# A change to a kernel

A Trainium2 kernel in raw Bass. Each change is traced through the code before it is run; then its result is given, and at the end why.

## The inputs

From the reference program:

~~~python
D_MODEL = 1024
BATCH = 1
SEQ = 512
DEPTH = 2
GRID_W = 64
CTX_LEN = 256
HEAD_DIM = 64
N_Q_HEADS = 8
N_KV_HEADS = 2
Q_GROUP = N_Q_HEADS // N_KV_HEADS
ATTN_W = N_Q_HEADS * HEAD_DIM
KV_W = N_KV_HEADS * HEAD_DIM
POOL_WINDOWS = (2, 4, 8, 16)
N_POOL_GROUPS = len(POOL_WINDOWS)
POOL_W = D_MODEL // 2
POOL_GROUP_W = POOL_W // N_POOL_GROUPS
CONV_W = D_MODEL // 2
CONV_K = 31
N_BRANCHES = 3
Q_END = ATTN_W
K_END = Q_END + KV_W
V_END = K_END + KV_W
P_END = V_END + POOL_W
C_END = P_END + 2 * CONV_W
IN_W = C_END + N_BRANCHES * D_MODEL
D_FF = -(-8 * D_MODEL // (3 * 256)) * 256
Q_BLOCK = 128
ROPE_THETA = 10000.0
EPS = 1e-6
kernel_name = 'hybrid_gqa_pool_conformer_prefix_dit'
_drawn_inputs = setup_inputs
def setup_inputs(seed: int = 0) -> dict:
    key = jax.random.key(seed)
    ks = jax.random.split(key, 32)
    f32 = jnp.float32
    D = D_MODEL
    def nrm(k, shape, scale):
        return jax.random.normal(k, shape, f32) * scale
    return {
        'x': nrm(ks[0], (BATCH, SEQ, D), 1.0),
        'c': nrm(ks[1], (BATCH, D), 1.0),
        'ctx': nrm(ks[2], (BATCH, CTX_LEN, D), 1.0),
        'c_ctx': nrm(ks[3], (D,), 1.0),
        'w_ada': nrm(ks[4], (DEPTH, D, 6 * D), 0.5 * D ** -0.5),
        'b_ada': nrm(ks[5], (DEPTH, 6 * D), 0.01),
        'g_pre1': 1.0 + nrm(ks[6], (DEPTH, D), 0.05),
        'g_post1': 1.0 + nrm(ks[7], (DEPTH, D), 0.05),
        'g_pre2': 1.0 + nrm(ks[8], (DEPTH, D), 0.05),
        'g_post2': 1.0 + nrm(ks[9], (DEPTH, D), 0.05),
        'w_in': nrm(ks[10], (DEPTH, D, IN_W), D ** -0.5),
        'q_norm': 1.0 + nrm(ks[11], (DEPTH, HEAD_DIM), 0.05),
        'k_norm': 1.0 + nrm(ks[12], (DEPTH, HEAD_DIM), 0.05),
        'w_attn_o': nrm(ks[13], (DEPTH, ATTN_W, D), ATTN_W ** -0.5),
        'pool_w': nrm(ks[14], (DEPTH, N_POOL_GROUPS, POOL_GROUP_W, POOL_GROUP_W), POOL_GROUP_W ** -0.5),
        'pool_scale': 1.0 + nrm(ks[15], (DEPTH, POOL_W), 0.05),
        'w_pool_o': nrm(ks[16], (DEPTH, POOL_W, D), POOL_W ** -0.5),
        'conv_dw': nrm(ks[17], (DEPTH, CONV_K, CONV_W), CONV_K ** -0.5),
        'conv_b': nrm(ks[18], (DEPTH, CONV_W), 0.01),
        'conv_ln_g': 1.0 + nrm(ks[19], (DEPTH, CONV_W), 0.05),
        'conv_ln_b': nrm(ks[20], (DEPTH, CONV_W), 0.01),
        'w_conv_o': nrm(ks[21], (DEPTH, CONV_W, D), CONV_W ** -0.5),
        'w_out': nrm(ks[22], (DEPTH, D, D), D ** -0.5),
        'w_ffn_in': nrm(ks[23], (DEPTH, D, 2 * D_FF), D ** -0.5),
        'w_ffn_out': nrm(ks[24], (DEPTH, D_FF, D), D_FF ** -0.5),
    }
def setup_inputs(seed=0):
    import zlib
    import numpy as np
    out = dict(_drawn_inputs(seed))
    spreads = {}
    factors = {'ctx': 4.27,
     'b_ada': 2.752,
     'g_post1': 2.727,
     'g_post2': 2.798,
     'q_norm': 8.0,
     'k_norm': 8.0,
     'pool_scale': 3.311,
     'conv_b': 8.0,
     'conv_ln_g': 4.166,
     'conv_ln_b': 28.013}
    for name, (base, spread) in spreads.items():
        noise = np.random.default_rng([zlib.crc32(name.encode()), seed]).standard_normal(out[name].shape)
        drawn = base * np.exp(spread * noise) if base else spread * noise
        out[name] = __import__('jax').numpy.asarray(drawn.astype(out[name].dtype))
    for name, factor in factors.items():
        out[name] = (out[name] * factor).astype(out[name].dtype)
    return out
~~~

## The kernel

This version passes the check below. Parts that the changes do not touch are left out, as marked.

~~~python
from contextlib import ExitStack
import numpy as np
import concourse.bass as bass
from concourse import mybir
F32 = mybir.dt.float32
F32R = mybir.dt.float32r
ACT = mybir.ActivationFunctionType
ALU = mybir.AluOpType
AX = mybir.AxisListType
P = 128
D = 1024
KT = D // P
CTX, LAT = 256, 512
T = CTX + LAT
LAYERS = 2
# ... lines 16 to 26 left out
RING = 4
RAW = 2
ADA = 48
S_KV, S_Q, S_CONV, S_P0, S_POOL, S_P2, S_OUT, S_FF = 0, 4, 8, 16, 32, 56, 72, 80
# ... lines 31 to 36 left out
SLABS = _s
# ... lines 38 to 43 left out
K_ORDER = ((0, 1, 2, 3, 4, 5, 6, 7), (0, 4, 1, 5, 2, 6, 3, 7))
# ... lines 45 to 80 left out
def build(nc, io, known):
    noted = {}
    class Tally:
        def __init__(self, name):
            self.name, self.sem, self.n = name, ctx.enter_context(nc.semaphore(name)), 0
            tallies[name] = self
        def up(self, *name):
            self.n += 1
            if name:
                assert name not in noted, name
                noted[name] = (self.name, self.n)
            return self.sem, 1
        def ago(self, back=0):
            return self.sem, max(self.n - back, 1)
    tallies = {}
    def seen(*name):
        if name not in known:
            assert not known, name
            return tallies["rounded"].sem, 1
        tally, value = known[name]
        return tallies[tally].sem, value
    ctx = ExitStack()
    with ctx:
        def sb(name, shape, dt=F32):
            return ctx.enter_context(nc.sbuf_tensor(name, [P] + shape, dt))
# ... lines 106 to 142 left out
        hh, hl, fh, fl, pad4, y_tmp = overlay(
# ... lines 144 to 148 left out
        raw = sb("w_raw", [RAW, KT * P])
        wh, wl = sb("w_h", [RING, KT * P], F32R), sb("w_l", [RING, KT * P], F32R)
# ... lines 151 to 156 left out
        mod = sb("mod", [LAYERS, ADA, 2])
        gain = sb("gain", [LAYERS, 4, KT, 2])
# ... lines 159 to 165 left out
        ps = ctx.enter_context(nc.psum_tensor("ps", [P, 8, 512], F32))
        psf = ps[:].rearrange("p b n -> p (b n)")
        A = [psf[:, 0:1024], psf[:, 1024:2048]]
        B = psf[:, 2048:3072]
# ... lines 170 to 172 left out
        def token_sum(kind, c, n):
            c += (2048 if kind in ("post1", "post2", "conv") else 3584 if kind in ("gsq", "xgy") else
                  512 if kind == "pre1" else 3072)
# ... lines 176 to 179 left out
        def sem(name):
            return ctx.enter_context(nc.semaphore(name))
        w_loaded = [sem(f"w_loaded{k}") for k in range(RAW)]
        ada_loaded = [sem(f"ada_loaded{k}") for k in range(2)]
        ada_first_loaded = [sem(f"ada_first_loaded{k}") for k in range(ADA_SLOTS)]
        c_loaded, const_loaded, tables_loaded, x_stored, x_spilled, x_back, out_stored = (
            sem(n) for n in ("c_loaded", "const_loaded", "tables_loaded", "x_stored", "x_spilled", "x_back", "out_stored"))
        inverse_stored, inverse_loaded = sem("inverse_stored"), sem("inverse_loaded")
        x_loaded = [sem(f"x_loaded{k}") for k in range(KT)]
        rounded, split, used = Tally("rounded"), sem("split"), sem("used")
# ... lines 190 to 193 left out
        act_hi = Tally("act_hi")
        act_out = Tally("act_out")
        dve_tmp = Tally("dve_tmp")
# ... lines 197 to 200 left out
        def lo_of(ly):
            return 0 if ly == 0 else CTX
        def chunks(lo):
            return ([(0, CTX, 1)] if lo == 0 else []) + [(CTX, T, 0)]
        def at(w, c0, c1):
            return w[:, 256 + c0:256 + c1]
        def units(ly):
            out, b = [], 0
            for h in range(HEADS):
                for q0, nq, nk in ([(CTX, 2, T), (CTX + 2 * P, 2, T)] + ([(0, 1, CTX)] if ly == 0 else [])):
# ... lines 211 to 232 left out
        def key_value_pieces():
            return ([(at(A[1], 0, CTX), 0, CTX, True, False), (at(A[1], CTX, T), CTX, T, True, True)],
                    [(psf[:, 1024:1024 + CTX], 0, CTX, False, True), (at(A[0], CTX, T), CTX, T, True, True)])
        def product_pieces():
            return ((CTX, T, psf[:, 0:LAT]), (0, CTX, psf[:, 2048 + T:2048 + T + CTX]))
        def value_steps(us):
            todo, out = [], {}
            for u in range(3, len(us) + 3):
                if us[u - 3][3] == us[u - 3][4] - 1:
                    parts = 1 if us[u - 3][2] == CTX else 2
# ... lines 243 to 248 left out
        def q_tiles(unit):
            return 2 if unit[2] == CTX else 1
# ... lines 251 to 260 left out
        def turned(unit, half):
            n = KT // 2 - 1 if q_tiles(unit) == 1 else CTX // P
            return psf[:, 2048 + LAT * half:2048 + LAT * half + n * P]
        def key_rows(ap, unit, half):
            h, q0, nk, q, nq, b = unit
            if q_tiles(unit) == 2:
                return ap[:, 0:CTX // P, half * P:(half + 1) * P]
            return ap[:, 3 * half:3 * half + 3, q * P:(q + 1) * P]
        def group_columns(ap, g):
            return ap.rearrange("p (k c) -> p k c", c=P)[:, :, HD * g:HD * (g + 1)]
        def by_key(ap):
            return ap.rearrange("p (k q) -> p k q", q=P)
        def low_half(b):
            return t1[0:HD, 2 * P * (b % 2):2 * P * (b % 2 + 1)]
# ... lines 275 to 280 stand in the diff
            n = T - lo_of(ly)
            c = {"post1": 2048, "post2": 2048, "pre1": 3072, "pre2": 3072 if ly else 2048}[st]
            return psf[:, c:c + n]
        def product(ly):
            c = 2048 + T - lo_of(ly)
            return psf[:, c:c + T - lo_of(ly)]
        block = ctx.enter_context(nc.Block())
        @block.sync
        def _(sp):
            total = LAYERS * SLABS
            def spread_inverse_sums(ly):
                lo = lo_of(ly)
                for j in range(BR):
                    sp.wait_ge(*seen("inverse", ly, j))
# ... lines 295 to 304 left out
            def load(s, blocks):
                if s == SLABS + RING + RAW:
# ... lines 307 to 309 left out
                if s % SLABS == S_CONV + 2 + RING:
                    spread_inverse_sums(s // SLABS)
                if s >= RAW:
                    sp.wait_ge(split, s - RAW + 1)
                sp.dma_start(raw[:, s % RAW, 0:blocks * P], io["w"][s][:, 0:blocks * P]).then_inc(
                    w_loaded[s % RAW], 16)
# ... lines 316 to 319 left out
            def load_run(a, b):
                for s in range(a, b):
                    load(s, slab_blocks(s % SLABS))
# ... lines 323 to 331 left out
            for n in range(2, ADA_START):
                if n == ADA_SLOTS:
                    load_run(2, RING)
                load_first(n)
            sp.dma_start(const[:, C_BLK:NC], io["const"][:, C_BLK:NC]).then_inc(tables_loaded, 16)
            at_s = RING
            for k, slab in ADA_STEPS.values():
                stop = min(slab + RING + 1, total)
                load_run(at_s, stop)
                at_s = stop
                load_ada(k)
                load_ada(k + 1)
            load_run(at_s, total)
        @block.gpsimd
        def _(pool):
            def split_run(a, b):
                for s in range(a, b):
                    n = P * slab_blocks(s % SLABS)
                    pool.wait_ge(rounded.sem, s + 1)
                    nc.gpsimd.tensor_tensor(wl[:, s % RING, 0:n], raw[:, s % RAW, 0:n], wh[:, s % RING, 0:n],
                                            ALU.subtract).then_inc(split, 1)
# ... lines 353 to 362 left out
            def add_x(ly, st, lo, k):
# ... lines 364 to 367 left out
                nc.gpsimd.tensor_tensor(x[:, k, lo:T], x_old[:, k, lo:T], acc[:, k, lo:T], ALU.add).then_inc(
                    *pool_norm.up("x", ly, st, k))
            def ff_lows():
                pool.wait_ge(*seen("stat", 0, "pre2"))
                pool.wait_ge(*seen("fh", "shift"))
                nc.gpsimd.tensor_tensor(fl[:, :, 0:2], mod[:, 0, 3 * KT:4 * KT, :], fh[:, :, 0:2],
                                        ALU.subtract).then_inc(*pool_norm.up("fl", "shift"))
                for k in range(KT):
                    pool.wait_ge(*seen("fh", k))
                    pool.wait_ge(*seen("ft", k))
                    nc.gpsimd.tensor_tensor(fl[:, k, 2:2 + T], ns[:, k, :], fh[:, k, 2:2 + T],
                                            ALU.subtract).then_inc(*pool_norm.up("fl", k))
            def lows(ly, st, lo, tiles=range(KT)):
                for k in tiles:
                    pool.wait_ge(*seen("hh", ly, st, k))
                    pool.wait_ge(*seen("tb", ly, st, k))
                    nc.gpsimd.tensor_tensor(hl[:, k, lo:T], scaled_tile(k)[:, lo:T], hh[:, k, lo:T],
                                            ALU.subtract).then_inc(*pool_norm.up("hl", ly, st, k))
            split_run(0, 2)
            lows(0, "pre1", 0, range(2))
            split_run(2, RING)
            lows(0, "pre1", 0, range(2, 6))
            split_run(RING, RING + 1)
            lows(0, "pre1", 0, range(6, KT))
            at_s = RING + 1
            for ly in range(LAYERS):
                lo = lo_of(ly)
                split_run(at_s, ly * SLABS + S_CONV + 1 + RING)
                at_s = ly * SLABS + S_CONV + 1 + RING
# ... lines 397 to 402 left out
                for j in range(KT):
                    stop = ly * SLABS + S_OUT + j + RING
                    split_run(at_s, stop)
                    at_s = stop
# ... lines 407 to 409 left out
                    ff_lows()
                else:
                    for k in pool_adds:
                        add_x(1, "post1", lo, k)
                    lows(1, "pre2", lo, K_ORDER[1])
                if ly == 0:
                    for j in range(KT):
                        stop = FF_OUT[2] + j + RING
                        split_run(at_s, stop)
                        at_s = stop
                        if j < KT - 1:
                            x_times(ly, "post2", lo, j)
                    split_run(at_s, SLABS + RING)
                    at_s = SLABS + RING
# ... lines 424 to 429 stand in the diff
                        add_x(ly, "post2", lo, k)
        @block.tensor
        def _(pe):
            last_use = {}
            def take(w, *name):
                if w in last_use:
                    pe.wait_ge(*seen("free", *last_use[w]))
                last_use[w] = name
            def gemm(out, slabs, xh, xl, cols, k_ready=None, first=0, within={}):
                kt = 0
                n_k = sum(nb for _, nb in slabs)
                for s, nb in slabs:
                    pe.wait_ge(split, s + 1)
                    for b in range(nb):
                        if k_ready is not None:
                            pe.wait_ge(*k_ready(kt))
                        for n, (w, m) in enumerate(((wh, xh), (wh, xl), (wl, xh))):
                            for c0, c1, _ in cols:
                                ins = nc.tensor.matmul(
                                    at(out, c0, c1), w[:, s % RING, b * P:(b + 1) * P], m[:, kt, first + c0:first + c1],
# ... lines 450 to 454 left out
            def gemm_pair(pieces, blocks, xs, high_ready, low_ready, first=0, between=None, after=None):
# ... lines 456 to 460 left out
                for n_step, (kind, i) in enumerate(steps):
                    sa, sb, b, k = blocks[i]
                    if kind == "high":
                        if i == 0 or blocks[i - 1][0] != sa:
                            pe.wait_ge(split, sb + 1)
# ... lines 466 to 469 left out
                    for out, s in zip(pieces, (sa, sb)):
                        for n, (w, m) in enumerate(((wh, xh), (wl, xh)) if kind == "high" else ((wh, xl),)):
                            for ap, c0, c1, first_in_bank, last_in_bank in out:
                                ins = nc.tensor.matmul(ap, w[:, s % RING, b * P:(b + 1) * P],
# ... lines 474 to 480 left out
            def keep_warm(s, n):
                pe.wait_ge(split, s + 1)
                for _ in range(n):
                    nc.tensor.matmul(psf[:, 512:1024], wh[:, s % RING, 0:P], wh[:, s % RING, 0:512], start=True, stop=True)
# ... lines 485 to 497 left out
            def shift_tile(k):
                n = 2 * k
                if k:
                    pe.wait_ge(*seen("shift", k - 1))
# ... lines 502 to 524 left out
            def spread(lo, kind, *name, heads=1, w="B", to=None):
                take(w, "spread", *name)
# ... lines 527 to 535 left out
                ins.then_inc(*pe_done.up("spread", *name))
            def t_cols(t):
                return lambda c0, c1: t[:, c0:c1]
            def renorm(ly, st, lo, nxt, s, fill):
                pe.wait_ge(*seen("yadd", ly, st, KT - 2))
                if nxt:
                    pe.wait_ge(*seen("uadd", ly, st, KT - 2))
                token_sums(t3, lo, st, stop=False)
                if nxt:
# ... lines 545 to 548 left out
                if nxt:
                    noted[("free", "warm", ly, st)] = noted[("stat", ly, st)]
                    keep_warm(s, fill[1])
                spread(lo, st, ly, st, to=factor(ly, st))
                if nxt:
# ... lines 554 to 556 left out
                    token_sums(gsq_sum, lo, "gsq", start=False).then_inc(*pe_done.up("stat", *nxt))
# ... lines 558 to 565 left out
            token_sums(scaled_tile(0), 0, "pre1").then_inc(*pe_done.up("stat", 0, "pre1"))
            fill(1, LAT)
            last_use["B"] = last_use["OD"] = ("c_spread",)
            spread(0, "pre1", 0, "pre1", w=1, to=at(A[1], 0, T))
            pe.wait_ge(*seen("x_sq"))
            fill(1, CTX, 1)
            shift_tile(0)
            fill(1, CTX, 1)
            shift_tile(1)
            fill(1, CTX, 1)
            pe.wait_ge(*seen("free", "spread", 0, "pre1"))
            fill(2, LAT)
            for ly in range(LAYERS):
                s0 = ly * SLABS
                lo = lo_of(ly)
                cols, full = chunks(lo), chunks(0)
                def high_ready(k):
                    return seen("hh", ly, "pre1", k)
                def low_ready(k):
                    return seen("hl", ly, "pre1", k)
                def q_slab(n):
                    take(tile_bank[n], "gemm", ly, n)
                    gemm(A[tile_bank[n]], [(s0 + S_Q + int(n[1]), 8)], hh, hl, cols)
# ... lines 589 to 602 left out
                gemm_pair(key_value_pieces(), [(s + i // 4 * 2, s + i // 4 * 2 + 1, i % 4, k) for i, k in enumerate(K_ORDER[ly])],
                          (hh, hl), high_ready, low_ready, after=None if ly else shift_late)
# ... lines 605 to 612 left out
                spread(0, "k", ly, "k", heads=KV)
# ... lines 614 to 679 left out
                for j in range(1, BR):
                    s = s0 + S_CONV + 2 * j
                    take(0, "cgate", ly, j)
                    gemm(A[0], [(s, 8)], hh, hl, cols)
                    take(1, "cval", ly, j)
                    gemm(A[1], [(s + 1, 8)], hh, hl, cols)
                def branch(b, xh, xl, j, ready=None):
                    s = s0 + (S_P0, None, S_P2)[b] + 2 * j
                    take(0, "gate", ly, b, j)
                    gemm(A[0], [(s, 8)], hh, hl, cols)
                    take(1, "value", ly, b, j)
                    gemm(A[1], [(s + 1, 4)], xh, xl, cols, None if j else ready)
                def pool_gate(j):
                    take(0, "gate", ly, 1, j)
                    gemm(A[0], [(s0 + S_STEP["gate", j], 8)], hh, hl, cols)
# ... lines 695 to 700 left out
                for kind, g in POOL_ORDER[:7]:
                    if kind == "u":
                        take(0, "pin", ly, g)
                        gemm(A[0], [(s0 + S_STEP["u", g], 8)], hh, hl, cols)
# ... lines 705 to 708 left out
                for j in range(KT):
# ... lines 710 to 714 left out
                    if j == 5:
                        spread(lo, "conv", ly, "conv")
# ... lines 717 to 728 left out
                if ly:
                    spread(lo, "pre2", ly, "pre2", w="OD", to=factor(ly, "pre2"))
                    keep_warm(s0 + S_FF, 6)
                def spread_late(k):
                    if k == KT - 1:
                        pe.wait_ge(*seen("x", 0, "post1", KT - 1))
                        spread(0, "pre2", 0, "pre2", to=factor(0, "pre2"))
                ff_x, ff_cols, first = ((hh, hl), cols, 0) if ly else ((fh, fl), [(-2, CTX, 1), (CTX, T, 0)], 2)
                f0 = 0
                for g, nf in enumerate(GROUPS):
                    for f in range(f0, f0 + nf):
                        s = s0 + FF_IN[g] + 2 * (f - f0)
                        if f == 0:
                            take(0, "ffa", ly, f)
                            take(1, "ffb", ly, f)
                            if ly == 0:
                                pe.wait_ge(*seen("fh", "shift"))
                                pe.wait_ge(*seen("fl", "shift"))
                                gemm_pair(pair_pieces(ff_cols), [(s, s + 1, k, k) for k in K_ORDER[0]], ff_x,
                                          lambda k: seen("fh", k), lambda k: seen("fl", k), first, spread_late)
                            else:
                                gemm_pair(pair_pieces(ff_cols), [(s, s + 1, k, k) for k in K_ORDER[1]], ff_x,
                                          lambda k: seen("hh", ly, "pre2", k), lambda k: seen("hl", ly, "pre2", k))
                            continue
# ... lines 753 to 762 left out
                renorm(ly, "post2", lo, (1, "pre1") if ly == 0 else None, SLABS, (3, 3, 6))
                if ly == 0:
                    spread(0, "pre1", 1, "pre1", w="OD", to=factor(0, "pre1"))
                    keep_warm(SLABS, 8)
        @block.scalar
        def _(act):
            nxt = [0]
            total = LAYERS * SLABS
            def rounds(s):
                while nxt[0] <= min(s, total - 1):
                    n = nxt[0]
                    nb = slab_blocks(n % SLABS)
                    act.wait_ge(w_loaded[n % RAW], 16 * (n // RAW + 1))
                    if n >= RING:
                        act.wait_ge(used, n - RING + 1)
                    nc.scalar.activation(wh[:, n % RING, 0:nb * P], raw[:, n % RAW, 0:nb * P],
                                         ACT.Copy).then_inc(*rounded.up())
                    nxt[0] += 1
            def result_of(s):
                rounds(s + RING - 1)
                act.wait_ge(used, s + 1)
            def squares_in():
                for k in range(KT):
                    act.wait_ge(x_loaded[k], 16)
                    nc.scalar.activation(scaled_tile(k), x[:, k, :], ACT.Square).then_inc(*act_tmp.up("sq", k))
            def first_high():
                act.wait_ge(*seen("spread", 0, "pre1"))
                nc.scalar.activation(t1[:, 0:T], at(A[1], 0, T), ACT.Copy).then_inc(
                    *act_out.up("free", "spread", 0, "pre1"))
                rounds(1)
                def shift(k):
                    act.wait_ge(*seen("ada", k))
                    nc.scalar.activation(mod[:, 0, k, :], shift_sums(k), ACT.Identity,
                                         bias=vec[:, 0, V_BADA + k:V_BADA + k + 1]).then_inc(*act_tmp.up("shift", k))
                def modulated(out, k, tally, *name):
                    for c0, c1, s in chunks(0):
                        ins = nc.scalar.activation(out[:, c0:c1], x[:, k, c0:c1], ACT.Identity,
                                                   scale=gain[:, 0, 0, k, s:s + 1], bias=mod[:, 0, k, s:s + 1])
                    ins.then_inc(*tally.up(*name))
                shift(0)
                for k in range(KT):
                    act.wait_ge(*seen("shift", k))
                    act.wait_ge(*seen("gain", k))
                    act.wait_ge(*seen("xn", k))
                    modulated(hh[:, k], k, act_hi, "hh", 0, "pre1", k)
                    if k + 1 < KT:
                        shift(k + 1)
                    modulated(scaled_tile(k), k, act_tmp, "tb", 0, "pre1", k)
                    if k in (1, 5, 6):
                        rounds({1: RING - 1, 5: RING, 6: RING + 1}[k])
            def table_for(function):
                nc.scalar.activation(spare[:], ones[:, 0:1], function)
            def ff_high():
                nc.scalar.activation(fh[:, :, 0:2], mod[:, 0, 3 * KT:4 * KT, :], ACT.Copy).then_inc(
                    *act_hi.up("fh", "shift"))
                for k in range(KT):
                    act.wait_ge(*seen("x", 0, "post1", k))
                    for out, at0, tally, name in ((fh, 2, act_hi, "fh"), (ns, 0, act_tmp, "ft")):
                        for c0, c1, s in chunks(0):
                            ins = nc.scalar.activation(out[:, k, at0 + c0:at0 + c1], x[:, k, c0:c1], ACT.Copy,
                                                       scale=gain[:, 0, 2, k, s:s + 1])
                        ins.then_inc(*tally.up(name, k))
                    if k == 3:
                        root("pre2", TT, 0, "pre2")
                act.dma_start(io["xs"][:, KT - 1, :], x[:, KT - 1, :]).then_inc(x_spilled, 16)
                table_for(ACT.Tanh)
                act.wait_ge(*seen("spread", 0, "pre2"))
                act.wait_ge(x_spilled, 16)
                act.wait_ge(*seen("ft", KT - 1))
                nc.scalar.activation(x[:, KT - 1, :], factor(0, "pre2"), ACT.Copy).then_inc(*act_out.up("scale"))
                noted[("free", "spread", 0, "pre2")] = noted[("scale",)]
            def root(kind, n, *name, scale=1.0):
                act.wait_ge(*seen("var", *name))
                buf = token_rs[:, TOK[kind]:TOK[kind] + n]
# ... lines 837 to 844 stand in the diff
                                                       bias=mod[:, ly, shift + k, s:s + 1])
                        ins.then_inc(*tally.up(name, ly, st, k))
                        act.wait_ge(*tally.ago())
            def y_squares(ly, st, lo, j, src, scale):
                if j >= 2:
                    act.wait_ge(*seen("yadd", ly, st, j - 2))
                nc.scalar.activation((t1, t2)[j % 2][:, lo:T] if j else t3[:, lo:T], src, ACT.Square,
                                     scale=scale).then_inc(*act_tmp.up("ysq", ly, st, j))
            def y_gain_squares(ly, st, lo, j):
                if j >= 2:
                    act.wait_ge(*seen("uadd", ly, st, j - 2))
                act.wait_ge(*seen("gy", ly, st, j))
                nc.scalar.activation(gsq[:, j % 2, lo:T] if j else at(B, lo, T), acc[:, j, lo:T],
                                     ACT.Square).then_inc(*act_out.up("gsq", ly, st, j))
            def y_gained(ly, st, lo, j, src, which):
                if st == "post2":
                    act.wait_ge(*seen("ysq", ly, st, j))
                for c0, c1, s in chunks(lo):
                    ins = nc.scalar.activation(acc[:, j, c0:c1], src[:, c0 - lo:c1 - lo], ACT.Copy,
                                               scale=gain[:, ly, which, j, s:s + 1])
# ... lines 865 to 875 left out
            for ly in range(LAYERS):
                s0 = ly * SLABS
                lo = lo_of(ly)
                cols, full = chunks(lo), chunks(0)
                root("pre1", TT, ly, "pre1")
                if ly == 0:
                    first_high()
                else:
                    h_high(ly, "pre1", 0, 0)
                def evict(name, gain_col, l0):
# ... lines 886 to 888 left out
                    nc.scalar.activation(scaled[:, l0:T], at(w, l0, T), ACT.Copy,
                                         scale=vec[:, ly, gain_col:gain_col + 1]).then_inc(
                        *act_out.up("free", "gemm", ly, name))
                def q_high(name):
                    act.wait_ge(*seen("roped", ly, name))
                    j, scaled = int(name[1]), tile_rows[name][1]
                    for p in range(2):
                        ins = nc.scalar.activation(qs[64 * p:64 * p + 64, 2 * j + p, lo:T],
                                                   scaled[64 * p:64 * p + 64, lo:T], ACT.Copy)
                    ins.then_inc(*act_hi.up("hi", ly, name))
                rounds(s0 + S_KV + RING + 1)
                act.wait_ge(used, s0 + S_KV + 4)
                evict("k", V_KN, 0)
                result_of(s0 + S_Q)
# ... lines 903 to 905 left out
                for g in range(KV):
                    nc.scalar.activation(vv[:, :, g, 0:HD], group_columns(at(B, 0, T), g), ACT.Copy).then_inc(
                        *(act_hi.up("vh", ly) if g else act_hi.up()))
                result_of(s0 + S_Q + 1)
                evict("q1", V_QN, lo)
                act.wait_ge(*seen("roped", ly, "k"))
                for kv in range(KV):
                    for p in range(2):
                        ins = nc.scalar.activation(kk[64 * p:64 * p + 64, 2 * kv, :],
                                                   tile_rows["k"][1][64 * kv:64 * kv + 64, 0:T], ACT.Copy)
                ins.then_inc(*act_hi.up("hi", ly, "k"))
                q_high("q0")
                result_of(s0 + S_Q + 2)
# ... lines 919 to 921 left out
                result_of(s0 + S_Q + 3)
# ... lines 923 to 944 left out
                def o_out(b, h, q0):
                    act.wait_ge(*seen("pv", ly, b))
                    act.wait_ge(*(seen("free", "pv", ly, b - 2) if b >= 2 else seen("free", "cval", ly, 0)))
                    nc.scalar.activation(low_half(b), ODs[b % 2][HD:P, 0:2 * P], ACT.Copy).then_inc(
# ... lines 949 to 955 left out
                for u in range(1, len(us) + 4):
                    if u < len(us):
                        exponentials(u)
                    if u <= len(us):
# ... lines 960 to 962 left out
                        for half in range(2):
                            act.wait_ge(*seen("pt", ly, u - 1, half))
                            nc.scalar.activation(key_rows(pt(b)[0], us[u - 1], half), by_key(turned(us[u - 1], half)),
                                                 ACT.Copy).then_inc(*act_hi.up("pth", ly, u - 1, half))
# ... lines 967 to 970 left out
                def o_high(j):
                    act.wait_ge(*seen("o", ly, j))
                    nc.scalar.activation(oh[:, j, lo:T], o_raw[:, j, lo:T], ACT.Copy).then_inc(
                        *act_hi.up("oh", ly, j))
# ... lines 975 to 985 left out
                def branch(b):
                    for j in range(KT):
# ... lines 988 to 994 left out
                        rounds(s + RING)
                        if b == 2:
                            act.wait_ge(*seen("macc", ly, j))
                            nc.scalar.activation(mh[:, j, lo:T], acc[:, j, lo:T], ACT.Copy).then_inc(
                                *act_hi.up("mh", ly, j))
# ... lines 1000 to 1009 left out
                for kind, g in POOL_ORDER[:9]:
                    if kind == "gate":
                        pool_tanh(0)
                        continue
                    result_of(s0 + S_STEP[kind, g])
                    if kind == "u":
                        act.wait_ge(*(seen("dev", ly, g + 1) if g < BR - 1 else seen("pads", ly)))
                        for c0, c1, s in cols:
                            u0 = UC if s else UL
                            ins = nc.scalar.activation(t1[:, u0:u0 + c1 - c0], at(A[0], c0, c1), ACT.Copy)
# ... lines 1020 to 1024 left out
                        for c0, c1, s in cols:
                            u0 = UC if s else UL
                            ins = nc.scalar.activation(dh[:, c0:c1], d[:, u0:u0 + c1 - c0], ACT.Copy)
                        ins.then_inc(*act_hi.up("dh", ly, g))
# ... lines 1029 to 1048 left out
                def ln_act(j):
# ... lines 1050 to 1059 left out
                    nc.scalar.activation(ych[:, j, lo:T], ct[:, j, lo:T], ACT.Copy, scale=0.5).then_inc(
                        *act_hi.up("ych", ly, j))
# ... lines 1062 to 1080 left out
                for j in range(KT):
# ... lines 1082 to 1087 left out
                    noted[("free", "out", ly, j)] = noted[("gy", ly, "post1", j)]
# ... lines 1089 to 1097 left out
                for g, nf in enumerate(GROUPS):
                    for f in range(f0, f0 + nf):
# ... lines 1100 to 1106 left out
                        else:
                            rounds(s + RING - 1)
# ... lines 1109 to 1115 left out
                        rounds(s + RING)
                        act.wait_ge(*seen("ffv", ly, f))
                        nc.scalar.activation(midh[:, f - f0, lo:T], t3[:, lo:T], ACT.Copy, scale=0.5).then_inc(
                            *act_hi.up("midh", ly, f))
# ... lines 1120 to 1125 left out
                    for j in range(KT):
                        result_of(s0 + FF_OUT[g] + j)
                        if g == 0:
                            nc.scalar.activation(acc[:, j, lo:T], at(A[j % 2], lo, T), ACT.Copy).then_inc(
# ... lines 1130 to 1136 left out
                rounds(s0 + SLABS + RING - 1)
                root("post2", TT, ly, "post2")
                if ly:
                    for k in range(KT):
                        act.wait_ge(*seen("x", ly, "post2", k))
                        act.dma_start(io["out"][:, k, :], x[:, k, CTX:T]).then_inc(out_stored, 16)
                    act.wait_ge(out_stored, 16 * KT)
        @block.vector
        def _(dve):
            v = nc.vector
            def link(ins, tally, *name):
                ins.then_inc(*tally.up(*name))
                dve.wait_ge(*tally.ago())
            def variance(kind, first, cols, n, *name):
# ... lines 1151 to 1153 left out
                link(v.tensor_scalar(buf, token_sum(kind, c, cols), 1.0 / n, EPS, ALU.mult, ALU.add), dve_tmp)
                link(v.reciprocal(buf, buf), dve_tmp, "var", *name)
            def y_add(ly, st, lo, j):
                dve.wait_ge(*seen("ysq", ly, st, j))
                if j:
                    v.tensor_tensor(t3[:, lo:T], t3[:, lo:T], (t1, t2)[j % 2][:, lo:T], ALU.add).then_inc(
                        *dve_tmp.up("yadd", ly, st, j))
                    dve.wait_ge(*dve_tmp.ago())
                else:
                    noted[("yadd", ly, st, 0)] = noted[("ysq", ly, st, 0)]
            def gain_adds(ly, st, lo, j):
                if j == 0:
                    noted[("uadd", ly, st, 0)] = noted[("gsq", ly, st, 0)]
                    noted[("vadd", ly, st, 0)] = noted[("xgy", ly, st, 0)]
# ... lines 1168 to 1172 left out
                link(v.tensor_tensor(out, old, gsq[:, j % 2, lo:T], ALU.add), dve_tmp, "uadd", ly, st, j)
# ... lines 1174 to 1177 left out
                link(v.tensor_tensor(out, old, xgy[:, j % 2, lo:T], ALU.add), dve_tmp, "vadd", ly, st, j)
# ... lines 1179 to 1187 left out
            def post_scale(ly, st, lo, k):
                v.tensor_tensor(acc[:, k, lo:T], acc[:, k, lo:T], factor(ly, st), ALU.mult).then_inc(
                    *dve_tmp.up("rt", ly, st, k))
            def next_variance(ly, st, lo, nxt):
                t0 = lo // P
                n = TT - t0
                dve.wait_ge(*seen("stat", *nxt))
# ... lines 1195 to 1197 left out
                link(v.scalar_tensor_tensor(out=new, in0=token_sum("xgy", TOK["xgy"] + t0, n), scalar=2.0, in1=new,
                                            op0=ALU.mult, op1=ALU.add), dve_tmp)
                link(v.tensor_tensor(new, new, r, ALU.mult), dve_tmp)
                link(v.tensor_tensor(old, old, new, ALU.add), dve_tmp)
                buf = token_rs[:, TOK[nxt[1]] + t0:TOK[nxt[1]] + TT]
                link(v.tensor_scalar(buf, old, 1.0 / D, EPS, ALU.mult, ALU.add), dve_tmp)
                link(v.reciprocal(buf, buf), dve_tmp, "var", *nxt)
            def residual_in_psum(ly, lo, k):
                dve.wait_ge(x_loaded[k], 16 * (ly + 2))
                link(v.tensor_tensor(product(ly), acc[:, k, lo:T], factor(ly, "post1"), ALU.mult), dve_tmp)
                link(v.tensor_tensor(x[:, k, lo:T], xm[:, k, lo:T], product(ly), ALU.add), dve_tmp, "x", ly, "post1", k)
            def residual_in_parts(k):
                for c0, c1, out in product_pieces():
                    v.tensor_tensor(out, acc[:, k, c0:c1], factor(0, "post2")[:, c0:c1], ALU.mult).then_inc(*dve_tmp.up())
                for n, (c0, c1, out) in enumerate(product_pieces()):
                    dve.wait_ge(*dve_tmp.ago(1))
                    ins = v.tensor_tensor(x[:, k, c0:c1], x[:, k, c0:c1], out, ALU.add)
                    ins.then_inc(*dve_tmp.up(*(("x", 0, "post2", k) if n else ())))
            def renorm_ff():
                variance("post1", 0, TT, D, 0, "post1")
                gain_adds(0, "post1", 0, KT - 1)
                dve.wait_ge(*seen("spread", 0, "post1"))
                for k in range(KT):
                    residual_in_psum(0, 0, k)
                    if k == 2:
                        next_variance(0, "post1", 0, (0, "pre2"))
                noted[("free", "spread", 0, "post1")] = noted[("x", 0, "post1", KT - 1)]
# ... lines 1225 to 1230 stand in the diff
                            scalar=gain[:, nxt[0], which, k, s:s + 1], in1=factor(ly, nxt[1])[:, c0 - lo:c1 - lo],
                            op0=ALU.mult, op1=ALU.mult)
                        ins.then_inc(*(dve_tmp.up("t", *nxt, k) if s == 0 else dve_tmp.up()))
                def residual(k):
                    if st == "post1":
                        residual_in_psum(ly, lo, k)
                    else:
                        residual_in_parts(k)
                variance(st, lo // P, (T - lo) // P, D, ly, st)
                gain_adds(ly, st, lo, KT - 1)
                dve.wait_ge(*seen("spread", ly, st))
                dve.wait_ge(*seen("gy", ly, st, KT - 1))
                residual(0)
                post_scale(ly, st, lo, 4)
                next_variance(ly, st, lo, nxt)
                for k in pool_adds[1:]:
                    post_scale(ly, st, lo, k)
                dve.wait_ge(*seen("spread", *nxt))
                for k in K_ORDER[1]:
                    if k in (1, 2, 3):
# ... lines 1251 to 1257 stand in the diff
                    post_scale(ly, st, lo, k)
                    if k not in pool_last:
                        dve.wait_ge(*dve_tmp.ago())
                        v.tensor_tensor(x[:, k, lo:T], x[:, k, lo:T], acc[:, k, lo:T], ALU.add).then_inc(
                            *dve_tmp.up("x", ly, st, k))
            def modulation(ly, g):
                m = mod[:, ly, 8 * g:8 * g + 8, :]
                b = vec[:, ly, V_BADA + 8 * g:V_BADA + 8 * g + 8]
                for s in range(2):
                    v.tensor_tensor(m[:, :, s], m[:, :, s], b, ALU.add).then_inc(*dve_out.up())
                dve.wait_ge(*dve_out.ago())
                if g in (0, 3):
                    return
                which, col = {1: (0, V_GPRE1), 2: (1, V_GPOST1), 4: (2, V_GPRE2), 5: (3, V_GPOST2)}[g]
                for s in range(2):
                    gv = vec[:, ly, col:col + KT]
                    if g in (1, 4):
                        ins = v.scalar_tensor_tensor(out=gain[:, ly, which, :, s], in0=m[:, :, s], scalar=1.0,
                                                     in1=gv, op0=ALU.add, op1=ALU.mult)
                    else:
                        ins = v.scalar_tensor_tensor(out=gain[:, ly, which, :, s], in0=m[:, :, s],
# ... lines 1279 to 1281 left out
            def ada_dots(k, tile, scratch, rows):
                for s in range(2):
                    link(v.tensor_tensor_reduce(out=scratch, in0=tile, in1=rows(s), scale=1.0, scalar=0.0,
                                                op0=ALU.mult, op1=ALU.add,
                                                accum_out=mod[:, k // ADA, k % ADA, s:s + 1]),
# ... lines 1287 to 1297 left out
            link(v.scalar_tensor_tensor(out=silu_c[:].rearrange("p a b -> p (a b)"),
                                        in0=silu_c[:].rearrange("p a b -> p (a b)"), scalar=1.0,
                                        in1=cvec[:].rearrange("p a b -> p (a b)"), op0=ALU.add, op1=ALU.mult),
# ... lines 1301 to 1304 left out
            v.tensor_scalar(scale_b[:], vec[:, 0, V_BADA + KT:V_BADA + 2 * KT], 1.0, None, ALU.add).then_inc(
                *dve_tmp.up())
            total = scaled_tile(0)
            for k in range(1, KT):
                dve.wait_ge(*seen("sq", k))
                link(v.tensor_tensor(total, total, scaled_tile(k), ALU.add), dve_tmp, "sq_sum", k)
            dve.wait_ge(*seen("c_spread"))
            v.tensor_copy(c_row[:, 0, :], c_spread(0)).then_inc(*dve_tmp.up())
            variance("pre1", 0, TT, D, 0, "pre1")
            v.tensor_copy(x_sq[:, 0], token_sum("pre1", TOK["pre1"], TT)).then_inc(*dve_tmp.up("x_sq"))
            v.tensor_copy(c_row[:, 1, :], c_spread(1)).then_inc(*dve_tmp.up())
            def scale_tile(k):
# ... lines 1317 to 1320 left out
                v.tensor_scalar(gain[:, 0, 0, k, :], mod[:, 0, ADA_PE + k, :], scale_b[:, k:k + 1], vec[:, 0, g:g + 1],
                                ALU.add, ALU.mult).then_inc(*dve_out.up("gain", k))
            def by_token_factor(k):
                dve.wait_ge(*seen("free", "spread", 0, "pre1"))
# ... lines 1325 to 1329 left out
            noted[("free", "c_spread")] = noted[("ada", ADA_START - 1)]
            for ly in range(LAYERS):
                s0 = ly * SLABS
                lo = lo_of(ly)
                cols, full = chunks(lo), chunks(0)
                def turn(name, l0):
# ... lines 1336 to 1345 left out
                    link(v.tensor_tensor(scaled[:, l0:T], scaled[:, l0:T], other[:, l0:T], ALU.add), dve_tmp,
                         *(() if name == "k" else ("roped", ly, name)))
                def q_low(name):
                    dve.wait_ge(*seen("hi", ly, name))
                    j, scaled = int(name[1]), tile_rows[name][1]
                    for a in range(2):
                        v.tensor_tensor(qs[64 - 64 * a:128 - 64 * a, 2 * j + a, lo:T], scaled[64 * a:64 * a + 64, lo:T],
                                        qs[64 * a:64 * a + 64, 2 * j + a, lo:T], ALU.subtract).then_inc(
                            *(dve_lo.up("tile", ly, name) if a else dve_lo.up()))
                noted[("stat", ly, "q")] = noted[("stat", ly, "q3")]
# ... lines 1356 to 1358 left out
                for piece, c0, c1, _, _ in reversed(key_value_pieces()[1]):
                    if c0 == 0:
                        dve.wait_ge(*seen("free", "gemm", ly, "k"))
                    v.tensor_copy(tile_rows["v"][0][:, c0:c1], piece).then_inc(
# ... lines 1363 to 1365 left out
                for g in range(KV):
                    ins = v.tensor_tensor(vv[:, :, g, HD:P], group_columns(at(B, 0, T), g), vv[:, :, g, 0:HD],
                                          ALU.subtract)
                    ins.then_inc(*(dve_lo.up("free", "vt", ly) if g else dve_lo.up()))
                noted[("tile", ly, "v")] = noted[("free", "vt", ly)]
                dve.wait_ge(*seen("spread", ly, "k"))
                scaled = tile_rows["k"][1]
                link(v.tensor_tensor(scaled[:, 0:T], scaled[:, 0:T], at(B, 0, T), ALU.mult), dve_tmp, "roped", ly, "k")
                noted[("free", "spread", ly, "k")] = noted[("roped", ly, "k")]
                turn("q0", lo)
                dve.wait_ge(*seen("hi", ly, "k"))
                for a in range(2):
                    for p in range(2):
                        ins = v.tensor_tensor(kk[64 * p:64 * p + 64, 2 * a + 1, :], scaled[64 * a:64 * a + 64, 0:T],
                                              kk[64 * a:64 * a + 64, 2 * a, :], ALU.subtract)
# ... lines 1381 to 1403 left out
                v.scalar_tensor_tensor(out=t3[:, lo:T], in0=t1[:, lo:T], scalar=1.0, in1=at(A[1], lo, T),
                                       op0=ALU.add, op1=ALU.mult).then_inc(*dve_out.up("free", "cval", ly, 0))
                plan = value_steps(us)
                for u in range(1, len(us) + 5):
                    if 2 <= u < len(us):
                        biases(u)
                    if 2 <= u <= len(us) + 1:
                        ph, pl = pt(us[u - 2][5])
                        for half in range(2):
                            dve.wait_ge(*seen("pth", ly, u - 2, half))
                            v.tensor_tensor(key_rows(pl, us[u - 2], half), by_key(turned(us[u - 2], half)),
                                            key_rows(ph, us[u - 2], half), ALU.subtract).then_inc(
# ... lines 1416 to 1420 left out
                    for done, part, parts in plan.get(u - 1, ()):
                        if part == parts - 1:
# ... lines 1423 to 1425 left out
                            v.tensor_tensor(o_raw[p:p + HD, h // 2, q0:q0 + 2 * P], ODs[b % 2][0:HD, 0:2 * P],
                                            low_half(b), ALU.add).then_inc(
                                *dve_out.up("free", "pv", ly, b))
                def o_low(j):
                    dve.wait_ge(*seen("oh", ly, j))
                    v.tensor_tensor(ol[:, j, lo:T], o_raw[:, j, lo:T], oh[:, j, lo:T], ALU.subtract).then_inc(
# ... lines 1432 to 1438 left out
                def tap(j, t, shift):
# ... lines 1440 to 1443 left out
                FIRST = TAPS - 5 * (KT // 2)
# ... lines 1445 to 1463 left out
                def merge(b, j):
# ... lines 1465 to 1467 left out
                    if b == 0:
                        v.scalar_tensor_tensor(out=dst, in0=tt[:, lo:T], scalar=1.0, in1=at(A[1], lo, T),
                                               op0=ALU.add, op1=ALU.mult).then_inc(*dve_out.up(*name))
# ... lines 1471 to 1475 left out
                    if b == 2:
                        dve.wait_ge(*seen("mh", ly, j))
                        v.tensor_tensor(ml[:, j, lo:T], dst, mh[:, j, lo:T], ALU.subtract).then_inc(
                            *dve_lo.up("ml", ly, j))
                for i in range(KT):
                    merge(0, i)
                    for t in range(3 - i % 2):
                        for j in range(BR):
                            dve.wait_ge(*dve_tap.ago(BR - 1))
                            shift = i // 2 * 5 + FIRST + 3 * (i % 2) + t
                            tap(j, shift, shift).then_inc(*dve_tap.up())
# ... lines 1487 to 1493 left out
                for kind, g in POOL_ORDER[:9]:
                    if kind == "gate":
                        continue
                    if kind == "w":
                        dve.wait_ge(*seen("yph", ly, g))
                        v.scalar_tensor_tensor(out=ypl[:, g, lo:T], in0=at(A[1], lo, T),
                                               scalar=vec[:, ly, V_PS + g:V_PS + g + 1], in1=yph[:, g, lo:T],
                                               op0=ALU.mult, op1=ALU.subtract).then_inc(
# ... lines 1502 to 1538 left out
                def ln_centre():
# ... lines 1540 to 1542 left out
                    for j in range(BR):
                        v.tensor_tensor(cy[j], cy[j], ca[1], ALU.subtract).then_inc(*dve_tmp.up("cc", ly, j))
# ... lines 1545 to 1551 left out
                def ln_scale():
                    dve.wait_ge(*seen("spread", ly, "conv"))
# ... lines 1554 to 1556 left out
                def ln_silu(j):
# ... lines 1558 to 1561 left out
                    v.scalar_tensor_tensor(out=ycl[:, j, lo:T], in0=cy[j], scalar=0.5, in1=ych[:, j, lo:T],
                                           op0=ALU.mult, op1=ALU.subtract).then_inc(*dve_lo.up("ycl", ly, j))
# ... lines 1564 to 1594 left out
                for g, nf in enumerate(GROUPS):
                    for f in range(f0, f0 + nf):
# ... lines 1597 to 1606 left out
                        else:
# ... lines 1608 to 1612 left out
                            v.scalar_tensor_tensor(out=t2[:, lo:T], in0=t1[:, lo:T], scalar=1.0, in1=t2[:, lo:T],
                                                   op0=ALU.add, op1=ALU.mult).then_inc(*dve_tmp.up())
# ... lines 1615 to 1625 left out
                        v.scalar_tensor_tensor(out=midl[:, f - f0, lo:T], in0=t3[:, lo:T], scalar=0.5,
                                               in1=midh[:, f - f0, lo:T], op0=ALU.mult,
                                               op1=ALU.subtract).then_inc(*dve_lo.up("midl", ly, f))
# ... lines 1629 to 1759 left out
~~~

## The check

Each version is built for the chip and then run in the instruction-level simulator with its race detector on. The run must end, and the outputs must be finite and agree with the reference within bounds. A version can fail by a data race, a semaphore race, a deadlock, NaN or inf, wrong values, a read of memory that it has not written, or a refusal by the build. The simulator fills memory that was never written with NaN and refuses most reads of bytes that still belong to an earlier tile.

## Change 1, to the kernel above

~~~diff
--- before.py
+++ after.py
@@ -275,6 +275,7 @@
         def inverse_rows(j):
             return ada_raw[:, j % 2]
         pool_last, pool_adds = (0, 2, 4, 6), (4, 5, 6, 7)
+        late = K_ORDER[1][5:]
         def scaled_tile(n):
             return ns[:, n]
         def factor(ly, st):
@@ -424,6 +425,8 @@
                     for k in pool_adds:
                         add_x(0, "post2", 0, k)
                     lows(1, "pre1", 0, K_ORDER[1])
+                    at_s = SLABS + S_Q + 1
+                    pool.wait_ge(split, at_s)
                 else:
                     split_run(at_s, LAYERS * SLABS)
                     for k in pool_last:
@@ -837,8 +840,13 @@
                 nc.scalar.activation(buf, buf, ACT.Sqrt, scale=scale).then_inc(*act_tmp.up("rs", *name))
             def h_high(ly, st, lo, shift):
                 for k in K_ORDER[1]:
-                    act.wait_ge(*seen("t", ly, st, k))
+                    act.wait_ge(*seen("tb" if k in late else "t", ly, st, k))
                     t = scaled_tile(k)
+                    if k in late:
+                        nc.scalar.activation(hh[:, k, lo:T], t[:, lo:T], ACT.Copy).then_inc(*act_hi.up("hh", ly, st, k))
+                        if k == late[0] and st == "pre1":
+                            rounds(SLABS + S_Q)
+                        continue
                     for out, tally, name in ((hh[:, k], act_hi, "hh"), (t, act_tmp, "tb")):
                         for c0, c1, s in chunks(lo):
                             ins = nc.scalar.activation(out[:, c0:c1], t[:, c0:c1], ACT.Identity,
@@ -1225,6 +1233,16 @@
             def renorm(ly, st, lo, nxt, which, shift):
                 def scaled(k):
                     dve.wait_ge(*seen("x", ly, st, k))
+                    if k in late:
+                        for c0, c1, piece in product_pieces() if lo == 0 else [(lo, T, product(ly))]:
+                            s = int(c0 < CTX)
+                            link(v.scalar_tensor_tensor(
+                                out=piece, in0=x[:, k, c0:c1], scalar=gain[:, nxt[0], which, k, s:s + 1],
+                                in1=factor(ly, nxt[1])[:, c0 - lo:c1 - lo], op0=ALU.mult, op1=ALU.mult), dve_tmp)
+                            ins = v.tensor_scalar(scaled_tile(k)[:, c0:c1], piece, mod[:, nxt[0], shift + k, s:s + 1],
+                                                  None, ALU.add)
+                            link(ins, dve_tmp, *(("tb", *nxt, k) if c0 == 0 or lo else ()))
+                        return
                     for c0, c1, s in chunks(lo):
                         ins = v.scalar_tensor_tensor(
                             out=scaled_tile(k)[:, c0:c1], in0=x[:, k, c0:c1],
@@ -1251,7 +1269,12 @@
                         residual(k)
                     scaled(k)
                 noted[("free", "spread", ly, st)] = noted[("x", ly, st, 3)]
-                noted[("free", "spread", *nxt)] = noted[("t", *nxt, K_ORDER[1][-1])]
+                noted[("free", "spread", *nxt)] = noted[("tb", *nxt, late[-1])]
+                if nxt[1] == "pre1":
+                    s = SLABS + S_Q
+                    dve.wait_ge(split, s)
+                    dve.wait_ge(rounded.sem, s + 1)
+                    v.tensor_tensor(wl[:, s % RING], raw[:, s % RAW], wh[:, s % RING], ALU.subtract).then_inc(split, 1)
             def last_residual(ly, st, lo):
                 dve.wait_ge(*seen("spread", ly, st))
                 for k in range(KT):
~~~

### Trace

1. Hunks in order.
- `late = K_ORDER[1][5:]` is (6, 3, 7).
- Pool, layer 0 tail: `at_s = SLABS + S_Q + 1` and a wait on `split` for that value. Pool skips one slab.
- ACT `h_high`: late tiles wait on "tb", copy `t` into `hh`, and at k = 6 of "pre1" call `rounds(SLABS + S_Q)`.
- DVE `scaled`: late tiles go through PSUM `product_pieces()` or `product(ly)`, then add `mod` into `scaled_tile(k)`, naming "tb".
- DVE end of `renorm`: the free note becomes "tb" of tile 7. For "pre1", DVE splits slab SLABS+4 into `wl` and increments `split`.

2. Does the count on `split` still hold? Pool's layer 0 ends with `split_run(at_s, SLABS + RING)`, so Pool's increments reach SLABS+4. S_Q is 4 and RING is 4, so s = SLABS+4 in the DVE block. DVE waits `split >= SLABS+4`, which is every Pool increment so far, then raises it to SLABS+5. Pool waits for SLABS+5 before its next `split_run` starts at SLABS+5. No two incrementers can be in flight together, and each value has one possible source. PE's `split >= s + 1` for slab SLABS+4 is met only by DVE's increment. SP's load of slab SLABS+6 waits for SLABS+5, so `raw[:, s % RAW]` is not overwritten before DVE has read it.

3. Is the `wl` slot free when DVE writes it? Slot (SLABS+4)%4 was used by slab SLABS. ACT's `act.wait_ge(used, n - RING + 1)` asks `used >= SLABS+1` before rounding. DVE's `rounded.sem >= s + 1` comes after that, since one `rounded` increment belongs to each slab. Pool's earlier write of the slot is covered by `split >= s`. The full row is 8 blocks, and Q slabs are called with `(…, 8)`. The subtract has all operands in SBUF and is the same form Pool ran; DVE already subtracts `hh`-type operands elsewhere. Legal.

4. Can ACT's early `rounds` deadlock? Before it, `rounds(s0 + SLABS + RING - 1)` with s0 = 0 leaves nxt at SLABS+4, so exactly one slab is rounded. It needs slab SLABS retired by PE while `hh` of 3 and 7 do not yet exist. In `gemm_pair` layer 1, blocks i = 0..3 of slabs SLABS, SLABS+1 are k = 0, 4, 1, 5; i = 4, 5 are k = 2, 6; i = 6, 7 are k = 3, 7. The `steps` list (lines 456 to 460) is left out, so the lag of the low steps is not printed. Layer 0 gives a bound: `first_high` at k = 5, having issued `hh` only for i = 0..5, calls `rounds(RING)`, which waits `used >= 1`, slab 0 of the same block layout. `hh` 6 comes after that wait on the same ACT queue. A version that passes therefore retires the first slab with `hh` only up to i = 5. In layer 1 the call is after `hh` of k = 6, which is i = 5: the same supply. The reordered K_ORDER changes only labels.

5. The rest of that chain. PE needs `hl` for 0, 4, 1, 5 and possibly 2. Pool runs four `add_x` (their "rt" values come from `post_scale` calls that DVE issues before its tile loop), then `lows` in K_ORDER[1]; nothing there waits on DVE's split. The new Pool wait stands after `lows`. PE's pair wait `split >= sb + 1` asks at most SLABS+4, already reached. The load of slab SLABS+4 waits only for `split >= SLABS+3`. DVE's wait on `rounded` follows all its `scaled` calls, so ACT's tiles 3 and 7 are supplied before DVE blocks. No cycle in the printed lines. Layer 1's later `rounds(s0 + S_KV + RING + 1)` then does only SLABS+5.

6. PSUM for "pre1". `product_pieces()` gives columns 0:512 (bank 0) and 2816:3072 (bank 5, upper half). The factor is read at 3072:3840, banks 6 and 7. Could PE be writing bank 0 or 5? `key_value_pieces` covers 1280:1536 and 1024:1280 (bank 2), 1536:2048 (bank 3) and 512:1024 (bank 1). `keep_warm` writes bank 1. Layer 1's Q output starts at column CTX, which is 512, bank 1, in `A[0]` and 1536, bank 3, in `A[1]`. No overlap while tile 7 is being scaled.

7. Bank 5 belongs to B too. The note `("free", "spread", ly, st)` stays at "x" of tile 3, yet tiles 3 and 7 now use bank 5 after that point. Can a `take("B")` pass early? The next printed B use is the layer 1 "k" spread, after the full K/V product, which needs `hh` of tile 7, which needs "tb" of tile 7, the last DVE access. Ordered by data. Lines 589 to 602 are left out and cannot be checked.

8. PSUM for "pre2", layer 1. lo = 256, so `product(1)` starts at 2048 + 768 − 256 = 2560, columns 2560:3072, bank 5 alone. Factor "post1" is at 2048:2560 (bank 4) and "pre2" at 3072:3584 (bank 6). `keep_warm` is in bank 1. FF f = 0 takes banks through `take(0, …)` and `take(1, …)`; `pair_pieces` is not printed. `residual_in_psum` already writes this piece in the same loop, on the same engine.

9. Same-engine order on DVE. Each `link` waits for its own count, so the `tensor_scalar` sees the finished piece, as the Trainium skill's VectorE page demands for a read after write. For tile 3, `residual_in_parts` uses the same pieces; `dve.wait_ge(*seen("x", ly, st, k))` closes the reuse, since "x" is its last increment. The `scalar_tensor_tensor` has one PSUM tensor input and one SBUF input, and the `tensor_scalar` one PSUM input: within the skill's limit of one. Outputs are fp32.

10. Names and values. With lo = 0 the pieces run (256, 768) then (0, 256), and "tb" is named when c0 == 0, the last. With lo = 256 the single piece names it because `lo` is true. s = int(c0 < CTX) gives 0 for latent and 1 for context, as `chunks` does. `mod[:, nxt[0], shift + k, s]` is what ACT used as bias; DVE's own `modulation` wrote it, closing with `dve.wait_ge(*dve_out.ago())`. The calls passing `shift` are left out; the parameter already existed. "t" of late tiles vanishes, and both printed users, the ACT wait and the free note, were changed.

11. Readers of late tiles. ACT copies `t` to `hh` after "tb"; Pool's `lows` wait for "hh" and "tb" and subtract. No one rewrites `t` any more, so the dropped ACT wait `tally.ago()` protected nothing here. The values equal the old scale, factor and shift.

12. Weighing. No fault was found on printed lines. The riskiest new access is the DVE write of `wl` slot (SLABS+4)%4 together with its rise of `split`; `act.wait_ge(used, n - RING + 1)` ahead of `rounded`, and Pool's `pool.wait_ge(split, at_s)`, close it. What remains is the unseen `steps` order, bounded by layer 0, and the unseen `shift` argument. The forecast is a pass.

Verdict before the run: it passes the check (chance of passing: 83 in 100).

### Result

The version passed the check. It also gave the right result on a Trainium2 chip.

## Why change 1 passed

A near version failed with a data race:

~~~text
RaceCondition: Single-core race (core 0)
WRITE(ps) without proper synchronization with prior op READ(ps) which is DVE instruction #1197, but this WRITE is only synchronized with DVE instructions through #1196.
Prior Instruction I-18920 : DVE TensorScalarPtr wait:S[dve_tmp]>=367 out=[dt.float32@norm_tmp_set+4608:[[6144, 128], [1, 256]]] in=[dt.float32@ps_set+2816:[[4096, 128], [1, 256]], dt.float32@mod_set+109:[[192, 128], [1, 1]]] op0=AluOpType.add reverse0=False op1=AluOpType.bypass reverse1=False apply_transpose=False is_tensor_scalar_addr=False is_scalar_tensor_tensor=False is_tensor_tensor_scan=False negate_second_output=False  update:S[dve_tmp]++1
[cut]
~~~

From that version to this one:

~~~diff
--- before.py
+++ after.py
@@ -1242,5 +1242,5 @@
                             ins = v.tensor_scalar(scaled_tile(k)[:, c0:c1], piece, mod[:, nxt[0], shift + k, s:s + 1],
                                                   None, ALU.add)
-                            ins.then_inc(*(dve_tmp.up("tb", *nxt, k) if c0 == 0 or lo else dve_tmp.up()))
+                            link(ins, dve_tmp, *(("tb", *nxt, k) if c0 == 0 or lo else ()))
                         return
                     for c0, c1, s in chunks(lo):
~~~

The fragile place is the reuse of the `product_pieces()` PSUM between tiles. In the loop over `K_ORDER[1]`, `scaled(6)` is followed by tile 3, which first runs `residual(3)`. In layer 0 that is `residual_in_parts`, which issues two `tensor_tensor` writes into the pieces with no wait before or between them. The line that holds is `link(ins, dve_tmp, *(("tb", *nxt, k) if c0 == 0 or lo else ()))`: `link` makes DVE wait for the `tensor_scalar` that has just read the piece.

The near version only incremented there. Its message names that read. `mod_set+109` is 96 + 2*6 + 1, so layer 1, index 6, context column. `norm_tmp_set+4608` is 6*768, tile 6. `ps_set+2816` with 256 columns is the context piece. The last wait before tile 3 was the `link` on the preceding `scalar_tensor_tensor`, which fits "only synchronized with DVE instructions through #1196" while the read is #1197. The writer's line is cut; it is likely the second write of `residual_in_parts(3)`.

The deciding rule, that a later DVE write needs proper synchronization with an earlier DVE read of the same PSUM, comes from the message. The VectorE page measures only read after write. The near version on a chip: not run.

The trace in hindsight. The forecast was right. Step 9 came nearest, with "Each `link` waits for its own count", but applied it only to the `tensor_scalar` seeing a finished piece. Its "closes the reuse" is false for the risky direction: the wait on "x" of tile 3 stands after `residual(3)` has already overwritten the pieces. It orders tile 3's residual before `scaled(3)`; tile 6's read before that residual is ordered by the second `link`. Step 12 named the `wl` write as riskiest, while the near version failed on `ps`. The recounted slab, bank and `split` numbers in steps 2 to 8 agree with the code. Steps 4, 7, 8 and 10 left doubts on unprinted lines (`steps`, the B uses, `pair_pieces`, `shift`); the passing run settles them for this version. Step 7 is also wrong that the "k" spread is the next printed B use: DVE reads `at(B, 0, T)` into `vv` before it waits for that spread, so B holds V first; the passing run shows no harm from it.

To carry over. When scratch PSUM is newly shared between tiles on VectorE, check the last read of one tile against the first write of the next to the same bytes, including writes made by an unchanged helper that issues without waiting, and find the wait that covers that read.
